# A change to a kernel

A Trainium2 kernel in raw Bass. Each change is traced through the code before it is run; then its result is given, and at the end why.

## The inputs

From the reference program:

~~~python
D_MODEL = 1024
BATCH = 1
SEQ = 256
DEPTH = 2
N_MIXERS = 2
MIX_WIDTH = D_MODEL
MEM_TOKENS = 256
MEM_HEADS = 4
MEM_WIDTH = MIX_WIDTH // 4
MEM_HEAD_DIM = MEM_WIDTH // MEM_HEADS
MAIN_WIDTH = MIX_WIDTH - MEM_WIDTH
ML_HEADS = 4
ML_HEAD_DIM = MAIN_WIDTH // ML_HEADS
ML_CHUNK = 64
CONV_WIDTH = 4
MLA_HEADS = 6
MLA_NOPE = 128
MLA_ROPE = 64
MLA_QK = MLA_NOPE + MLA_ROPE
MLA_V = MAIN_WIDTH // MLA_HEADS
Q_LORA = 384
KV_LORA = 128
ROPE_THETA = 10000.0
Q_BLOCK = 128
D_FF = 3584
N_EXPERTS = 8
TOP_K = 2
EPS = 1e-6
ML_IN = 4 * MAIN_WIDTH + 2 * ML_HEADS + MEM_WIDTH
MLA_IN = Q_LORA + KV_LORA + MLA_ROPE + MEM_WIDTH
kernel_name = "hybrid_mlstm_mla_memory_moe"
_drawn_inputs = setup_inputs
def setup_inputs(seed: int = 0) -> dict:
    key = jax.random.key(seed)
    ks = iter(jax.random.split(key, 48))
    f32 = jnp.float32
    nrm = lambda shape, fan_in: jax.random.normal(next(ks), shape, f32) * fan_in ** -0.5
    gain = lambda n: 1.0 + 0.02 * jax.random.normal(next(ks), (n,), f32)
    x = jax.random.normal(next(ks), (BATCH, SEQ, D_MODEL), f32)
    mem = jax.random.normal(next(ks), (BATCH, MEM_TOKENS, D_MODEL), f32)
    offset = jax.random.randint(next(ks), (BATCH, 1), 0, 1024, dtype=jnp.int32)
    positions = offset + jnp.arange(SEQ, dtype=jnp.int32)[None, :]
    return {
        "x": x, "mem": mem, "positions": positions,
        "mem_norm": gain(D_MODEL), "w_mem_kv": nrm((D_MODEL, 2 * MEM_WIDTH), D_MODEL),
        "ln_mix0": gain(D_MODEL), "w_in0": nrm((D_MODEL, ML_IN), D_MODEL),
        "conv_w0": nrm((CONV_WIDTH, 2 * MAIN_WIDTH), CONV_WIDTH),
        "b_i0": 0.1 * jax.random.normal(next(ks), (ML_HEADS,), f32),
        "b_f0": 3.0 + 0.1 * jax.random.normal(next(ks), (ML_HEADS,), f32),
        "h_norm0": gain(ML_HEAD_DIM), "mq_norm0": gain(MEM_HEAD_DIM), "mk_norm0": gain(MEM_HEAD_DIM),
        "w_out0": nrm((MIX_WIDTH, D_MODEL), MIX_WIDTH),
        "ln_ffn0": gain(D_MODEL), "w_gate0": nrm((D_MODEL, D_FF), D_MODEL),
        "w_up0": nrm((D_MODEL, D_FF), D_MODEL), "w_down0": nrm((D_FF, D_MODEL), D_FF),
        "ln_mix1": gain(D_MODEL), "w_in1": nrm((D_MODEL, MLA_IN), D_MODEL),
        "cq_norm1": gain(Q_LORA), "ckv_norm1": gain(KV_LORA),
        "w_uq1": nrm((Q_LORA, MLA_HEADS * MLA_QK), Q_LORA),
        "w_ukv1": nrm((KV_LORA, MLA_HEADS * (MLA_NOPE + MLA_V)), KV_LORA),
        "q_norm1": gain(MLA_QK), "k_norm1": gain(MLA_QK),
        "mq_norm1": gain(MEM_HEAD_DIM), "mk_norm1": gain(MEM_HEAD_DIM),
        "w_out1": nrm((MIX_WIDTH, D_MODEL), MIX_WIDTH),
        "ln_ffn1": gain(D_MODEL), "w_router1": nrm((D_MODEL, N_EXPERTS), D_MODEL),
        "we_gate1": nrm((N_EXPERTS, D_MODEL, D_FF), D_MODEL),
        "we_up1": nrm((N_EXPERTS, D_MODEL, D_FF), D_MODEL),
        "we_down1": nrm((N_EXPERTS, D_FF, D_MODEL), D_FF),
    }
def setup_inputs(seed=0):
    import zlib
    import numpy as np
    out = dict(_drawn_inputs(seed))
    spreads = {}
    factors = {'mem_norm': 3.296,
     'b_i0': 64.0,
     'mq_norm0': 8.0,
     'mk_norm0': 4.388,
     'ln_mix1': 3.004,
     'cq_norm1': 4.691,
     'ckv_norm1': 3.122,
     'q_norm1': 2.763,
     'k_norm1': 4.873,
     'mq_norm1': 8.0,
     'mk_norm1': 8.0,
     'ln_ffn1': 4.959}
    for name, (base, spread) in spreads.items():
        noise = np.random.default_rng([zlib.crc32(name.encode()), seed]).standard_normal(out[name].shape)
        drawn = base * np.exp(spread * noise) if base else spread * noise
        out[name] = __import__('jax').numpy.asarray(drawn.astype(out[name].dtype))
    for name, factor in factors.items():
        out[name] = (out[name] * factor).astype(out[name].dtype)
    return out
~~~

## The kernel

This version passes the check below. Parts that the changes do not touch are left out, as marked.

~~~python
from contextlib import ExitStack
import concourse.bass as bass
from concourse import mybir
F32 = mybir.dt.float32
F32R = mybir.dt.float32r
I32 = mybir.dt.int32
ALU = mybir.AluOpType
ACT = mybir.ActivationFunctionType
AX = mybir.AxisListType.X
P = 128
EPS = 1e-6
ROPE_THETA = 10000.0
# ... lines 13 to 32 left out
):
    _, S, D = x.shape
    TB = S // P
    KD = D // P
    MH = 4
    MEMW = w_mem_kv.shape[1] // 2
    MD = MEMW // MH
# ... lines 40 to 45 left out
    NOPE = 128
    ROPE = MD
    HALF = ROPE // 2
    QKD = q_norm1.shape[0]
    AH = w_uq1.shape[1] // QKD
    VD = MAIN // AH
    QL = w_uq1.shape[0]
# ... lines 53 to 60 left out
    with ExitStack() as ctx:
        sem_of = {}
        def sem(name):
            if name not in sem_of:
                sem_of[name] = ctx.enter_context(nc.semaphore(name))
            return sem_of[name]
        def sb(name, shape, dt=F32, scope=ctx):
            return scope.enter_context(nc.sbuf_tensor(name, shape, dt))
        B = [ctx.enter_context(nc.psum_tensor(f"bank{i}", [P, 512], F32)) for i in range(8)]
# ... lines 70 to 75 left out
        xr = sb("xr", [P, TB, D])
# ... lines 77 to 79 left out
        before = sb("before", [P, P])
        negmask = sb("negmask", [P, 3, P])
        iota = sb("iota", [P, P])
# ... lines 83 to 92 left out
        q_cs = sb("q_cs", [P, TB, 2, 2, HALF])
        kmT = sb("kmT", [P, 2, S])
        vm = sb("vm", [P, TB, MEMW])
        small = sb("small", [P, 64])
        msmall = sb("msmall", [P, 4, TB * MH])
# ... lines 98 to 103 left out
        G = {name: a for name, (a, _) in rows.items()}
# ... lines 105 to 109 left out
        stat = sb("stat", [P, 5, 40])
# ... lines 111 to 127 left out
        with part:
            c1 = sb("c1", [P, TB, QL + P], scope=part)
            c2 = sb("c2", [P, TB, ROPE + MEMW], scope=part)
            qS = sb("qS", [P, TB, AH, QKD], scope=part)
            kS = sb("kS", [P, TB, AH, NOPE], scope=part)
            vS = sb("vS", [P, TB, AH, VD], scope=part)
            rotq = sb("rotq", [P, TB, AH, ROPE], scope=part)
            rotk = sb("rotk", [P, TB, AH, ROPE], scope=part)
            kr = sb("kr", [P, 4, TB, ROPE], scope=part)
            scr = sb("scr", [P, AH, 384], scope=part)
            qT = sb("qT", [P, AH, S], scope=part)
            kT = sb("kT", [P, AH, S], scope=part)
            qrT = sb("qrT", [P, AH // 2, S], scope=part)
            krT = sb("krT", [P, AH // 2, S], scope=part)
# ... lines 142 to 173 left out
        flat3 = lambda t: t.rearrange("p a b -> p (a b)")
        pT = flat(qS[:, :, :, :]).rearrange("p (h c) -> p h c", h=AH)
        mem_rows = (flat3(decay[:, :, :])[:, 0:D], late[:, :])
        kmTs_0, kmTs_1 = km[:, :, :], c1[:, 0, :].rearrange("p (a s) -> p a s", a=2)
        pm = lambda t, hd: flat3(xr[:, :, :])[:, (t * MH + hd) * S:(t * MH + hd + 1) * S]
        by_block = lambda ap: ap.rearrange("p (t s) -> p t s", t=TB)
        pmT_0 = lambda hd: by_block(flat3(og[:, :, :])[:, hd * 512:(hd + 1) * 512] if hd < 3 else late[:, 0:512])
        pmT_1 = lambda hd: xr[:, :, hd * S:(hd + 1) * S]
# ... lines 182 to 210 left out
        C_OUT1 = C_IN1 + len(chunks)
# ... lines 212 to 238 left out
        N_EARLY = 2 * KD
        N_ROW_DMAS = len(rows) - len(EARLY) + 2 + 4 + 1
        TILE_OUT0, TILE_IN1, TILE_OUT1 = 5, 7, 15
# ... lines 242 to 252 stand in the diff
        tile_bank = lambda t, tb: B[4 + 2 * (t % 2) + tb]
        def copied(t):
            return t + 1 if t <= TILE_OUT0 else t
# ... lines 256 to 259 left out
        def _(sp):
# ... lines 261 to 270 left out
            def small_rows():
                n_dma = 0
                sp.wait_ge(sem("pool_step"), 1)
# ... lines 274 to 279 left out
                for g, vec in ((G_QN, q_norm1), (G_KN, k_norm1)):
                    sp.dma_start(gain_rows[g:g + 1, :], vec.rearrange("(o n) -> o n", o=1)[:, 0:NOPE]).then_inc(
                        sem("rows_here"), 16)
                    n_dma += 1
                for g, vec in ((G_MQ[0], mq_norm0), (G_MQ[1], mq_norm1), (G_MK[0], mk_norm0), (G_MK[1], mk_norm1)):
                    sp.dma_start(gain_rows[g:g + 1, :].rearrange("o (r d) -> o r d", r=2),
                                 vec.rearrange("(o r d) -> o r d", o=1, r=1).to_broadcast([1, 2, MD])).then_inc(
# ... lines 287 to 300 left out
                def step(c, f, last=None, more=more):
                    for w in (gate, up):
                        for j in range(2):
                            fetch(c, UP, w(j, f), more)
                            c += 1
                    if last is not None:
                        for j in range(2):
                            fetch(c, DOWN, down(j, last), more)
                            c += 1
# ... lines 310 to 314 left out
            for c, src in straight.items():
                if c < C_FFN:
                    if c != C_MEM:
                        fetch(c, sizes[c], src)
                    if c == RAW_SLOTS - 1:
                        small_rows()
                        sp.dma_start(qrope_bc[:, :], q_norm1[NOPE:QKD].partition_broadcast(P)).then_inc(
                            sem("tables_here"), 16)
                        sp.dma_start(krope_bc[:, :], k_norm1[NOPE:QKD].partition_broadcast(P)).then_inc(
# ... lines 324 to 365 left out
        def _(pool):
            n = 0
            def step(ins):
                nonlocal n
                n += 1
                ins.then_inc(sem("pool_step"), 1)
            def fill(t, value, pattern, base, cm, op, other):
                step(pool.memset(t, value))
                pool.wait_ge(sem("pool_step"), n)
# ... lines 375 to 379 left out
            pool.wait_ge(sem("pool_step"), n)
# ... lines 381 to 387 left out
            pool.wait_ge(sem("pool_step"), n)
# ... lines 389 to 399 left out
            pool.wait_ge(sem("pool_step"), n)
            pool.memset(small[:, 0:2], 0.0).then_inc(sem("consts_ready"), 1)
            def turn_halves(src, dst, t1, t2, c, s):
# ... lines 403 to 405 left out
                pool.wait_ge(sem("pool_step"), n)
                step(pool.tensor_tensor(dst[:, :, 0:HALF], t1, t2, ALU.subtract))
                pool.wait_ge(sem("pool_step"), n)
                step(pool.tensor_tensor(t1, b, c, ALU.mult))
                step(pool.tensor_tensor(t2, a, s, ALU.mult))
                pool.wait_ge(sem("pool_step"), n)
                return pool.tensor_tensor(dst[:, :, HALF:ROPE], t1, t2, ALU.add)
            pool.wait_ge(sem("tables_here"), 16 * 4)
            pool.wait_ge(sem("rope_ready"), 2)
            pool.wait_ge(sem("tile_evacuated"), copied(TILE_IN1 + 1))
            pool.tensor_tensor(kr[:, 0], k_r, k_r, ALU.mult).then_inc(sem("kr_squared"), 1)
            step(pool.tensor_tensor(kr[:, 1], k_r, krope_bc[:, :].unsqueeze(1).to_broadcast([P, TB, ROPE]), ALU.mult))
# ... lines 418 to 435 stand in the diff
            pool.dma_start(tokens(h_rows), h[:, :, :]).then_inc(sem("h_rows_here"), 16)
            pool.memset(y_out[:, :], 0.0).then_inc(sem("y_cleared"), 1)
            pool.wait_ge(sem("y_cleared"), 1)
# ... lines 439 to 459 left out
        def _(pe):
            def mm(o, a, b, start, stop, **kw):
                return pe.matmul(o, a, b, start=start, stop=stop, skip_group_check=True, **kw)
# ... lines 463 to 517 left out
            def proj(parts, n, ready=None, between=None, rows_first=False, turn_order=(1, 2, 3, 4), inside=None, late=None, behind_first=None):
                t = tiles[0]
                tiles[0] += 1
                if t >= 2:
                    pe.wait_ge(sem("tile_evacuated"), copied(t - 2))
                columns(parts, n, [tile_bank(t, tb) for tb in range(TB)], ready, between, rows_first, turn_order,
                        inside, late, behind_first=behind_first)
            def ukv(i):
                t, c = tiles[0], C_UKV + i
                tiles[0] += 1
                if i < 2:
                    pe.wait_ge(sem("tile_evacuated"), copied(t - 2))
                for half in range(2):
                    pe.wait_ge(lo_ready, 2 * c + half + 1)
                    w = [split_piece(x, c, (2, 256), half) for x in wS]
                    for tb in range(TB):
                        for a, b in TERMS:
                            last = mm(three_banks(t, tb)[:, half * 256:(half + 1) * 256],
                                      xT[a][:, 3, tb * P:(tb + 1) * P], w[b][:, 0, :], (a, b) == (0, 0), (a, b) == TERMS[-1])
                    last.then_inc(piece_used, 1)
# ... lines 538 to 544 stand in the diff
            pe.wait_ge(sem("ident_ready"), 1)
            keep_busy(12, 6)
            for t in range(TB):
                pe.wait_ge(sem(f"mem_here{t}"), 16)
# ... lines 549 to 570 left out
            def gates_turned():
                pe.wait_ge(sem("tile_evacuated"), 1)
# ... lines 573 to 600 left out
            for t in range(4):
# ... lines 602 to 605 left out
                for j in range(2):
# ... lines 607 to 620 left out
                            gates_turned()
                    if (t, j) == (0, 0):
                        rest_turned()
                    if (t, j) == (1, 0):
# ... lines 625 to 634 stand in the diff
                                  kmTs[r, hd // 2, :], True, True)
                    last.then_inc(sem("mem_scores"), 1)
            def mem_turned(layer):
                for hd in range(MH):
                    pe.wait_ge(sem("mem_probs"), MH * layer + hd + 1)
                    for t in range(TB):
                        for mb in range(2):
# ... lines 642 to 653 stand in the diff
            def head_blocks(hd):
                b = QB * (hd // 2)
                if hd % 2 == 0:
                    return (slice(0, P), b), (slice(0, LD - P), b + 1)
                return (slice(LD - P, P), b + 1), (slice(0, P), b + 2)
# ... lines 659 to 668 left out
            def head_sums():
                pe.wait_ge(sem("tile_evacuated"), 3)
                for hd in range(LH):
                    pe.wait_ge(sem("mweights_ready"), hd + 1)
                    bank = B[hd]
                    mm(bank[:, 0:LD + 1], decay[:, hd, 0:P], vA[:, 0, hd, 0:LD + 1], True, True)
                    mm(bank[:, S:S + LD + 1], decay[:, hd, P:S], vA[:, 0, hd, 0:LD + 1], True, False)
                    mm(bank[:, S:S + LD + 1], decay[:, hd, S:S + P], vA[:, 1, hd, 0:LD + 1], False, True).then_inc(
                        sem("mnum_psum"), 1)
            pe.wait_ge(sem("decay_exp"), LH)
# ... lines 679 to 685 stand in the diff
            def block_turned(t):
                pe.wait_ge(sem("rows_added"), t + 1)
                for k in range(KD):
# ... lines 689 to 777 left out
            def c1_turned():
                pe.wait_ge(sem("tile_evacuated"), copied(TILE_IN1))
# ... lines 780 to 784 left out
            pe.wait_ge(sem("tile_evacuated"), copied(TILE_IN1 + 1))
# ... lines 786 to 793 left out
            def heads_turned(src, b, dst):
                for hd in (2 * b, 2 * b + 1):
                    for t in range(TB):
                        last = pe.transpose(dst[:, (hd % 2) * S + t * P:(hd % 2) * S + (t + 1) * P],
                                            src[:, t, hd, 0:NOPE], ident[:, :])
                last.then_inc(sem("headsT_psum"), 1)
            def pair_turned(src, j, dst):
                for t in range(TB):
# ... lines 802 to 820 stand in the diff
                for t in range(TB):
                    dst = bank[:, 0:P] if t == 0 else bank[:, P:P + S]
                    q, k = slice(t * P, (t + 1) * P), slice(0, (t + 1) * P)
                    mm(dst, qT[:, hd, q], kT[:, hd, k], True, False)
                    last = mm(dst, qrT[r, hd // 2, q], krT[r, hd // 2, k], False, True)
                last.then_inc(sem("scores_psum"), 1)
            def probs_turned(hd):
                pe.wait_ge(sem("probs_ready"), hd + 1)
                for i in range(3):
                    last = pe.transpose(B[4 + hd % 4][:, i * P:(i + 1) * P], scr[:, hd, i * P:(i + 1) * P], ident[:, :])
                last.then_inc(sem("pT_psum"), 1)
            def values(hd):
                pe.wait_ge(sem("pT_ready"), hd + 1)
                bank, c = B[(2, 3, 0)[hd // 2]], (hd % 2) * S
                mm(bank[:, c:c + P], vS[:, 0, hd, :], pT[:, hd, 0:P], True, True)
                mm(bank[:, c + P:c + S], vS[:, 0, hd, :], pT[:, hd, P:S], True, False)
                last = mm(bank[:, c + P:c + S], vS[:, 1, hd, :], pT[:, hd, S:S + P], False, True)
                if hd % 2:
                    last.then_inc(sem("xT_psum"), 1)
            def mem_rows_turned():
                for kk in range(2):
                    for t in range(TB):
# ... lines 843 to 873 stand in the diff
            probs_turned(4)
            values(3)
            values(4)
            probs_turned(5)
            proj(full(C_OUT1, 512), 512, ready=22, turn_order=(2, 3, 4, 1), behind_first=lambda: values(5))
            proj(full(C_OUT1 + 2, 512), 512, rows_first=True)
# ... lines 880 to 899 left out
            mm(B[5][:, 2 * NE:3 * NE], ones[:, :], mask[:, 1, :], False, True).then_inc(sem("slots_psum"), 1)
# ... lines 901 to 913 left out
            def turn_next(u):
                pe.wait_ge(sem("onehot_ready"), u + 2)
                pe.wait_ge(sem("turned"), u + 1)
# ... lines 917 to 1046 left out
        def _(act):
            steps = [0]
            def step(ins):
                steps[0] += 1
                ins.then_inc(sem("act_step"), 1)
            def settle():
                act.wait_ge(sem("act_step"), steps[0])
# ... lines 1054 to 1063 left out
            def splits_to(p):
                while done[0] <= p:
                    split_high(done[0], shape_of(done[0] // 2))
                    done[0] += 1
# ... lines 1068 to 1081 left out
            def high_T(nk, base, gain, bank0=0, after=None, k0=0):
                for b in range(nk // 2):
# ... lines 1084 to 1086 left out
                    for kk in range(2):
                        k = 2 * b + kk
                        ins = act.activation(xT_hi[:, k0 + k, :], B[bank0 + b][:, kk * S:(kk + 1) * S], ACT.Copy,
                                             scale=1.0 if gain is None else gains[:, gain + k:gain + k + 1])
# ... lines 1091 to 1093 left out
            act.wait_ge(sem("pool_step"), 1)
# ... lines 1095 to 1127 left out
            ins.then_inc(sem("tile_evacuated"), 1)
            def qk_out(t):
# ... lines 1130 to 1136 left out
                for q in range(QB):
                    b = QB * t + q
                    w = (TAPS - 1) * QKB + b
                    ins = act.activation(qkT[:, b, :], B[2 * (t % 2) + q // 2][:, (q % 2) * S:(q % 2 + 1) * S], ACT.Copy,
                                         scale=convw[:, w:w + 1])
# ... lines 1142 to 1168 left out
            def mem_exps(layer):
                act.wait_ge(sem("mem_bias"), layer + 1)
                for hd in range(MH):
                    for t in range(TB):
                        c = t * MH + hd
                        ins = act.activation(pm(t, hd), B[hd][:, t * S:(t + 1) * S], ACT.Exp,
                                             bias=msmall[:, 1, c:c + 1], scale=msmall[:, 0, c:c + 1],
                                             accum_out=msmall[:, 2, c:c + 1])
                    ins.then_inc(sem("mem_probs"), 1)
            def mem_turned(layer, pmT):
                for hd in range(MH):
                    act.wait_ge(sem("mem_pT_psum"), MH * layer + hd + 1)
                    act.activation(pmT(hd), by_block(B[hd][:, :]), ACT.Copy).then_inc(sem("mem_pT"), 1)
# ... lines 1182 to 1186 left out
                ins.then_inc(sem("tile_evacuated"), 1)
# ... lines 1188 to 1196 left out
                    ins.then_inc(sem("tile_evacuated" if tb else "gate_first"), 1)
# ... lines 1198 to 1225 left out
            def half_sumsq(t, half):
                r = slice(half * 512, (half + 1) * 512)
                sumsq(h[:, t, r], 2 * t + half, xr[:, t, r]).then_inc(sem("sumsq_ready"), 1)
            act.wait_ge(sem("tile_evacuated"), copied(TILE_OUT0))
            for t in range(TB):
                half_sumsq(t, 0)
            for t in range(TB):
                act.wait_ge(sem("rows_added"), t + 1)
                half_sumsq(t, 1)
                for b in range(2):
                    act.wait_ge(sem("xT_psum"), 12 + 2 * t + b + 1)
                    for kk in range(4):
                        k = 4 * b + kk
                        ins = act.activation(xT_hi[:, k, t * P:(t + 1) * P], B[2 * t + b][:, kk * P:(kk + 1) * P], ACT.Copy,
                                             scale=gains[:, G["ffn0"] + k:G["ffn0"] + k + 1])
                    ins.then_inc(sem("xT_hi_ready"), 1)
            rows_added[0] = TB
            def silu_gate(c, more, n):
# ... lines 1244 to 1246 left out
                for tb in range(TB):
                    ins = act.activation(silu_g[:, tb * FC:(tb + 1) * FC], B[tb][:, :], ACT.Silu,
                                         scale=stat[:, 4, 36 + tb:37 + tb])
# ... lines 1250 to 1287 left out
            for tb in range(TB):
                ins = act.activation(c1[:, tb, :], tile_bank(TILE_IN1, tb)[:, :], ACT.Copy,
                                     scale=stat[:, 4, 36 + tb:37 + tb])
            ins.then_inc(sem("tile_evacuated"), 1)
            act.wait_ge(sem("tile_evacuated"), copied(TILE_IN1))
            for n, cols in enumerate((slice(0, QL), slice(QL, QL + P))):
                for tb in range(TB):
                    act.activation(scr[:, 2 * n + tb, 0:cols.stop - cols.start], c1[:, tb, cols],
                                   ACT.Square, accum_out=stat[:, 0, L0 + 2 * n + tb:L0 + 1 + 2 * n + tb]).then_inc(
# ... lines 1297 to 1301 left out
            for tb in range(TB):
                ins = act.activation(c2[:, tb, :], tile_bank(TILE_IN1 + 1, tb)[:, 0:320], ACT.Copy,
                                     scale=stat[:, 4, 36 + tb:37 + tb])
            ins.then_inc(sem("tile_evacuated"), 1)
# ... lines 1306 to 1308 left out
            def ukv_out(i):
                whole(C_UKV + i + 1)
                for part_i, dst in ((0, kS), (1, vS)):
# ... lines 1312 to 1315 left out
                    ins.then_inc(sem("keys_copied" if part_i == 0 else "tile_evacuated"), 1)
            def uq_out(i):
                whole(C_UQ + i + 1)
                for tb in range(TB):
                    ins = act.activation(qS[:, tb, 2 * i:2 * i + 2, :].rearrange("p h d -> p (h d)"),
                                         three_banks(TILE_UQ + i, tb)[:, 0:384], ACT.Copy,
                                         scale=stat[:, 4, L0 + tb:L0 + 1 + tb])
# ... lines 1323 to 1331 stand in the diff
            two = lambda ap: ap.rearrange("p h s -> p (h s)")
            ukv_out(0)
            act.wait_ge(sem("tile_evacuated"), copied(TILE_IN1 + 1))
            act.activation(mq_squares.rearrange("p (t n) -> p t n", t=TB), c2[:, :, ROPE:], ACT.Square).then_inc(
# ... lines 1336 to 1339 left out
            act.activation(qmT[:, :, :].rearrange("p a s -> p (a s)"), B[2][:, :], ACT.Copy).then_inc(sem("qmT_copied"), 1)
            splits_to(2 * C_UQ + 5)
            ukv_out(2)
# ... lines 1343 to 1364 stand in the diff
            def probs_exp(hd):
                act.wait_ge(sem("score_bias"), hd + 1)
                for t in range(TB):
                    c = t * AH + hd
                    part_s = scr[:, hd, 0:P] if t == 0 else scr[:, hd, P:P + S]
# ... lines 1370 to 1381 stand in the diff
            probs_turned(2)
            high_T(2, 22, None, bank0=3, k0=6)
            splits_to(2 * C_OUT1 + 2)
            probs_exp(4)
            probs_turned(3)
# ... lines 1387 to 1395 left out
            act.wait_ge(sem("tile_evacuated"), copied(TILE_OUT1))
            for t in range(TB):
                sumsq(h[:, t, 0:512], 2 * t, xr[:, t, 0:512]).then_inc(sem("sumsq_ready"), 1)
# ... lines 1399 to 1401 left out
            for t in range(TB):
                act.wait_ge(sem("rows_added"), 2 * TB + t + 1)
                sumsq(h[:, t, 512:1024], 2 * t + 1, xr[:, t, 512:1024]).then_inc(sem("sumsq_ready"), 1)
            act.wait_ge(sem("sumsq_ready"), 8 * TB)
            for t in range(TB):
                act.activation(xr[:, t, :], h[:, t, :], ACT.Copy).then_inc(sem("rows_kept"), 1)
            def gathered(u):
                for b in range(2):
                    act.wait_ge(sem("gather_psum"), 2 * u + b + 1)
                    for kk in range(4):
                        k = 4 * b + kk
                        ins = act.activation(xT_hi[:, k, 0:P], B[b][:, kk * P:(kk + 1) * P], ACT.Copy,
                                             scale=gains[:, G["ffn1"] + k:G["ffn1"] + k + 1])
                    ins.then_inc(sem("gather_hi"), 1)
            def e_silu(c, more, n):
# ... lines 1417 to 1419 left out
                act.activation(silu_g[:, 0:FC], B[0][:, :], ACT.Silu, scale=gslot[:, 1:2]).then_inc(sem("esilu_done"), 1)
# ... lines 1421 to 1424 left out
            def keep_gate(u):
                act.wait_ge(sem("slots_known"), u + 1)
                act.activation(gslot[:, :], slot[:, 0:2], ACT.Copy).then_inc(sem("turned"), 1)
            def unit(u, last=False):
# ... lines 1429 to 1432 left out
                act.wait_ge(sem("turned"), u + 1)
# ... lines 1434 to 1466 left out
                for half in range(2):
                    if last and half:
                        act.wait_ge(piece_used, 2 * (C_MOE + FFN_CHUNKS + more))
                    act.activation((ys_hi if last else y_out)[:, half * 512:(half + 1) * 512], B[4 + half][:, :], ACT.Copy,
                                   scale=gslot[:, 0:1]).then_inc(sem("ys_hi" if last else "y_scaled"), 1)
# ... lines 1472 to 1475 left out
            act.activation(rt[:, 8, :, 0:1], rt[:, 7, :, 0:1], ACT.Exp).then_inc(sem("top_exp"), 1)
# ... lines 1477 to 1493 left out
        def _(dve):
            steps = [0]
            def step(ins):
                steps[0] += 1
                ins.then_inc(sem("dve_step"), 1)
            def settle():
                dve.wait_ge(sem("dve_step"), steps[0])
            def chain(ins):
                step(ins)
                settle()
# ... lines 1504 to 1509 left out
            def splits_to(p):
                while done[0] <= p:
                    split_low(done[0], shape_of(done[0] // 2))
                    done[0] += 1
            def variance(n, width, c0=0):
                chain(dve.tensor_scalar(stat[:, 1, c0:c0 + n], stat[:, 0, c0:c0 + n], ROOT_SCALE / width, ROOT_SCALE * EPS,
                                        ALU.mult, ALU.add))
            def rsqrt(n, c0=0):
                v, t, r = stat[:, 1, c0:c0 + n], stat[:, 2, c0:c0 + n], stat[:, 4, c0:c0 + n]
                chain(dve.tensor_scalar(r.bitcast(I32), v.bitcast(I32), -0.5, RSQRT_BITS, ALU.mult, ALU.add))
                chain(dve.tensor_tensor(t, r, r, ALU.mult))
                chain(dve.tensor_tensor(t, t, v, ALU.mult))
                chain(dve.scalar_tensor_tensor(out=t, in0=t, scalar=-10.0 / 3.0, in1=t, op0=ALU.add, op1=ALU.mult))
                chain(dve.scalar_tensor_tensor(out=r, in0=t, scalar=5.0, in1=r, op0=ALU.add, op1=ALU.mult))
                chain(dve.tensor_tensor(t, r, r, ALU.mult))
                chain(dve.scalar_tensor_tensor(out=t, in0=t, scalar=9.0 / 64.0, in1=v, op0=ALU.mult, op1=ALU.mult))
                chain(dve.scalar_tensor_tensor(out=r, in0=t, scalar=-3.0, in1=r, op0=ALU.add, op1=ALU.mult))
# ... lines 1527 to 1581 left out
            dve.wait_ge(sem("tile_evacuated"), 1)
# ... lines 1583 to 1635 left out
            dve.tensor_scalar(kmTs_0, kmT[:, :, :], small[:, 40:41], float(MD) ** -0.5, ALU.mult, ALU.mult).then_inc(
# ... lines 1637 to 1642 left out
            def mem_max(layer):
                for hd in range(MH):
                    dve.wait_ge(sem("mem_scores"), MH * layer + hd + 1)
                    step(dve.tensor_reduce(msmall[:, 3, hd:hd + MH + 1:MH],
                                           B[hd][:, :].rearrange("p (t s) -> p t s", t=TB), AX, ALU.max))
                settle()
                dve.scalar_tensor_tensor(out=msmall[:, 1, :], in0=msmall[:, 3, :], scalar=-1.0, in1=msmall[:, 0, :],
                                         op0=ALU.mult, op1=ALU.mult).then_inc(sem("mem_bias"), 1)
            def mem_out(layer):
                dve.wait_ge(sem("mem_probs"), MH * (layer + 1))
                chain(dve.reciprocal(msmall[:, 3, :], msmall[:, 2, :]))
# ... lines 1654 to 1660 stand in the diff
            splits_to(2 * C_V + 9)
            splits_to(2 * C_V + 11)
            mem_out(0)
# ... lines 1664 to 1695 left out
            def gated(half, t):
                if t:
                    dve.wait_ge(sem("tile_evacuated"), 4 + half)
# ... lines 1699 to 1732 left out
            def rope_tables():
# ... lines 1734 to 1738 left out
                dve.tensor_tensor(q_cs[:, :, 1, 1, :], cos[:, :, :], g1, ALU.mult).then_inc(sem("q_tables"), 1)
            first_rows = [1]
            def add_tile(t, c, half):
# ... lines 1742 to 1751 left out
                if not half:
                    ins.then_inc(sem("tile_evacuated"), 1)
# ... lines 1754 to 1784 left out
            dve.tensor_copy(small[:, 62:63], stat[:, 4, 36:37]).then_inc(sem("ffn_scale"), 1)
# ... lines 1786 to 1819 left out
            for tb in range(TB):
                dve.wait_ge(sem("aT_hi_last"), tb + 1)
                dve.tensor_tensor(xT_lo[:, 0:FB, tb * P:(tb + 1) * P], B[tb][:, :].rearrange("p (q s) -> p q s", q=FB),
                                  F(xT_hi[:, 0:FB, tb * P:(tb + 1) * P]), ALU.subtract).then_inc(sem("aT_last"), 1)
# ... lines 1824 to 1842 left out
            dve.tensor_copy(small[:, 62:63], stat[:, 4, 36:37]).then_inc(sem("mix1_scale"), 1)
# ... lines 1844 to 1848 left out
            dve.tensor_copy(small[:, 62:63], stat[:, 4, L0:L0 + 1]).then_inc(sem("lora_scale"), 1)
# ... lines 1850 to 1854 left out
            dve.tensor_scalar(kmTs_1, kmT[:, :, :], small[:, 61:62], float(MD) ** -0.5, ALU.mult, ALU.mult).then_inc(
                sem("mem_ops_ready"), 1)
            splits_to(2 * C_UQ + 1)
            def key_sums(i):
                dve.wait_ge(sem("keys_copied"), i + 1)
                heads = slice(2 * i, 2 * i + 2)
                sq = k_squares[:, i * 512:(i + 1) * 512].rearrange("p (t h d) -> p t h d", t=TB, h=2)
                chain(dve.tensor_tensor(sq, kS[:, :, heads, :], kS[:, :, heads, :], ALU.mult))
# ... lines 1863 to 1871 stand in the diff
                              ALU.add).then_inc(sem("mq_summed"), 1)
            splits_to(2 * C_UQ + 3)
            key_sums(1)
            dve.wait_ge(sem("kr_squared"), 1)
            step(dve.tensor_reduce(stat[:, 0, 38:40], kr[:, 0], AX, ALU.add))
            splits_to(2 * C_UQ + 5)
            key_sums(2)
# ... lines 1879 to 1886 stand in the diff
            rkv = rk.rearrange("p (t h) -> p t h", t=TB)
            dve.wait_ge(sem("kr_turned"), 1)
            for t in range(TB):
# ... lines 1890 to 1905 stand in the diff
                                       B[(hd + 4) % 8][:, 0:384].rearrange("p (b c) -> p b c", b=3), negmask[:, :, :], ALU.add))
                top = stat[:, 3, 3 * hd:3 * hd + 3]
                chain(dve.tensor_reduce(top, scr[:, hd, :].rearrange("p (b c) -> p b c", b=3), AX, ALU.max))
                chain(dve.tensor_tensor(top[:, 1:2], top[:, 1:2], top[:, 2:3], ALU.max))
                dve.scalar_tensor_tensor(out=small[:, 12 + hd:12 + hd + AH + 1:AH], in0=top[:, 0:2], scalar=-1.0,
                                         in1=small[:, hd:hd + AH + 1:AH], op0=ALU.mult, op1=ALU.mult).then_inc(
                    sem("score_bias"), 1)
            def probs_scaled(hd):
                dve.wait_ge(sem("probs_exp"), hd + 1)
                rs = slice(36 + hd, 36 + hd + AH + 1, AH)
                chain(dve.reciprocal(small[:, rs], small[:, 24 + hd:24 + hd + AH + 1:AH]))
# ... lines 1917 to 1934 stand in the diff
            probs_scaled(4)
            softmax(5)
            low_T(2, 23, None, bank0=2)
            probs_scaled(5)
            low_T(2, 24, None, bank0=3, k0=2)
            splits_to(2 * C_OUT1 + 3)
# ... lines 1941 to 1981 left out
            scale = stat[:, 4, 36:36 + TB]
# ... lines 1983 to 1986 left out
            dve.tensor_tensor(rt[:, 7, :, 0], rt[:, 7, :, 1], scale, ALU.mult).then_inc(sem("top_diff"), 1)
# ... lines 1988 to 2003 left out
            def current(u):
                dve.tensor_copy(cur[:, 0:3, :].unsqueeze(1), tab[:, bass.ds(u, 1), :, :]).then_inc(sem("cur_ready"), 1)
# ... lines 2006 to 2051 left out
                dve.wait_ge(sem("turned"), u + 1)
# ... lines 2053 to 2163 left out
~~~

## The check

Each version is built for the chip and then run in the instruction-level simulator with its race detector on. The run must end, and the outputs must be finite and agree with the reference within bounds. A version can fail by a data race, a semaphore race, a deadlock, NaN or inf, wrong values, a read of memory that it has not written, or a refusal by the build. The simulator fills memory that was never written with NaN and refuses most reads of bytes that still belong to an earlier tile.

## Change 1, to the kernel above

~~~diff
--- before.py
+++ after.py
@@ -242,11 +242,12 @@
         TILE_UKV, TILE_UQ = TILE_IN1 + 2, TILE_IN1 + 5
         H12 = TB * AH
         Q0, MQ0, K0, L0 = 0, H12, H12 + TB * MH, 2 * H12 + TB * MH
-        three_banks = lambda t, tb: B[(6, 4, 0)[(t - TILE_UKV) % 3] + tb]
+        three_banks = lambda t, tb: B[(6, 4, 0, 6, 4, 6)[t - TILE_UKV] + tb]
         q2 = [scr[:, 0:4, :].rearrange("p a b -> p (a b)")[:, i * H12 * ROPE:(i + 1) * H12 * ROPE].rearrange(
             "p (t h a d) -> p t h a d", t=TB, h=AH, a=2) for i in range(2)]
-        q_squares = [flat3(xr[:, :, :])[:, 0:768], flat3(xr[:, :, :])[:, 768:1536],
-                     scr[:, 4:6, :].rearrange("p a b -> p (a b)")]
+        last_pair = scr[:, 4:6, :].rearrange("p a b -> p (a b)")
+        q_squares = [None, (last_pair[:, 0:384], last_pair[:, 384:768]),
+                     (c1[:, 1, 0:384], flat3(c2[:, :, :])[:, 0:384])]
         k_squares = kT[:, :, :].rearrange("p h s -> p (h s)")
         mq_squares = qT[:, :, :].rearrange("p h s -> p (h s)")[:, 0:TB * MEMW]
         k_r = c2[:, :, 0:ROPE]
@@ -418,18 +419,6 @@
             pool.wait_ge(sem("pool_step"), n)
             turn_halves(kr[:, 1], kr[:, 2], kr[:, 3, :, 0:HALF], kr[:, 3, :, HALF:], cos[:, :, :],
                         sin[:, :, :]).then_inc(sem("kr_turned"), 1)
-            pool.wait_ge(sem("q_tables"), 1)
-            for t in range(3):
-                heads = slice(2 * t, 2 * t + 2)
-                pool.wait_ge(sem("tile_evacuated"), copied(TILE_UQ + t))
-                for i in range(2):
-                    for tb in range(TB):
-                        step(pool.tensor_tensor(q2[i][:, tb, heads], qS[:, tb, heads, NOPE:].rearrange(
-                            "p h (a d) -> p h a d", a=2), q_cs[:, tb, i].unsqueeze(1).to_broadcast([P, 2, 2, HALF]), ALU.mult))
-                pool.wait_ge(sem("pool_step"), n)
-                step(pool.tensor_tensor(rotq[:, :, heads, 0:HALF], q2[0][:, :, heads, 0], q2[0][:, :, heads, 1], ALU.subtract))
-                pool.tensor_tensor(rotq[:, :, heads, HALF:ROPE], q2[1][:, :, heads, 0], q2[1][:, :, heads, 1],
-                                   ALU.add).then_inc(sem("q_turned"), 1)
             tokens = lambda rows: rows[0:S, :].rearrange("(b p) d -> p b d", p=P)
             pool.wait_ge(sem("rows_added"), 3 * TB)
             pool.dma_start(tokens(x_rows), h[:, :, :]).then_inc(sem("x_rows_here"), 16)
@@ -538,7 +527,7 @@
             def uq(i):
                 t = tiles[0]
                 tiles[0] += 1
-                pe.wait_ge(sem("tile_evacuated"), copied(t - 3))
+                pe.wait_ge(sem("tile_evacuated"), copied(t - (2 if i == 2 else 3)))
                 columns([(C_UQ + i, (3, 384), range(3))], 384, [three_banks(t, tb) for tb in range(TB)])
             def full(c, n):
                 return [(c, (KD // 2, n), range(0, 4)), (c + 1, (KD // 2, n), range(4, 8))]
@@ -625,10 +614,10 @@
                         keys_turned()
                     if (t, j) == (1, 1):
                         peaks()
-            def mem_scores(layer, kmTs):
+            def mem_scores(layer, kmTs, heads=range(MH)):
                 pe.wait_ge(sem("qk_copied"), 4)
                 pe.wait_ge(sem("mem_ops_ready"), layer + 1)
-                for hd in range(MH):
+                for hd in heads:
                     r = slice(MD * (hd % 2), MD * (hd % 2) + MD)
                     for t in range(TB):
                         last = mm(B[hd][:, t * S:(t + 1) * S], qmT[r, hd // 2, t * P:(t + 1) * P],
@@ -642,12 +631,12 @@
                             last = pe.transpose(B[hd][:, (t * 2 + mb) * P:(t * 2 + mb + 1) * P],
                                                 pm(t, hd)[:, mb * P:(mb + 1) * P], ident[:, :])
                     last.then_inc(sem("mem_pT_psum"), 1)
-            def mem_sums(layer, pmT):
+            def mem_sums(layer, pmT, bank):
                 for hd in range(MH):
                     pe.wait_ge(sem("mem_pT"), MH * layer + hd + 1)
                     for t in range(TB):
                         for mb in range(2):
-                            last = mm(B[0][:, (t * MH + hd) * MD:(t * MH + hd + 1) * MD],
+                            last = mm(bank[:, (t * MH + hd) * MD:(t * MH + hd + 1) * MD],
                                       pmT(hd)[:, t, mb * P:(mb + 1) * P],
                                       vm[:, mb, hd * MD:(hd + 1) * MD], mb == 0, mb == 1)
                 last.then_inc(sem("mem_out_psum"), 1)
@@ -679,7 +668,7 @@
             proj(full(C_V, 384), 384, between=lambda: mem_scores(0, kmTs_0))
             pe.wait_ge(sem("kmT_ready"), 1)
             proj(full(C_V + 2, 384), 384, between=lambda: mem_turned(0))
-            mem_sums(0, pmT_0)
+            mem_sums(0, pmT_0, B[0])
             proj(full(C_V + 4, 384), 384, between=head_scores, late=head_sums)
             proj(full(C_V + 6, 384), 384, rows_first=True)
             transpose_rows(lambda t, k: y[:, t, k * P:(k + 1) * P], KD, after=("y_ready", 0))
@@ -802,19 +791,22 @@
                     last = pe.transpose(dst[:, t * P:(t + 1) * P],
                                         src[:, t, 2 * j:2 * j + 2, :].rearrange("p h d -> p (h d)"), ident[:, :])
                 return last
-            pe.wait_ge(sem("tile_evacuated"), copied(TILE_UQ))
+            pe.wait_ge(sem("qmT_copied"), 1)
+            pe.wait_ge(sem("tile_evacuated"), copied(TILE_UQ + 1))
             heads_turned(qS, 0, B[3])
-            pe.wait_ge(sem("qmT_copied"), 1)
+            heads_turned(qS, 1, B[2])
+            mem_scores(1, kmTs_1, (0, 1))
             pe.wait_ge(sem("k_ready"), 1)
-            heads_turned(kS, 0, B[2])
-            pe.wait_ge(sem("tile_evacuated"), copied(TILE_UQ + 1))
-            pair_turned(rotk, 0, B[5][:, 0:S])
-            pair_turned(rotk, 1, B[5][:, S:2 * S]).then_inc(sem("headsT_psum"), 1)
-            pe.wait_ge(sem("q_turned"), 2)
-            pair_turned(rotq, 0, B[4][:, 0:S])
-            pair_turned(rotq, 1, B[4][:, S:2 * S]).then_inc(sem("headsT_psum"), 1)
-            heads_turned(qS, 1, B[7])
-            heads_turned(kS, 1, B[6])
+            heads_turned(kS, 0, B[4])
+            heads_turned(kS, 1, B[5])
+            pe.wait_ge(sem("tile_evacuated"), copied(TILE_UQ + 2))
+            pair_turned(rotk, 0, B[6][:, 0:S])
+            pair_turned(rotk, 1, B[6][:, S:2 * S]).then_inc(sem("headsT_psum"), 1)
+            pe.wait_ge(sem("headsT_ready"), 2)
+            mem_scores(1, kmTs_1, (2, 3))
+            pe.wait_ge(sem("q_turned"), 1)
+            pair_turned(rotq, 0, B[7][:, 0:S])
+            pair_turned(rotq, 1, B[7][:, S:2 * S]).then_inc(sem("headsT_psum"), 1)
             def scores(hd):
                 bank = B[(hd + 4) % 8]
                 r = slice(ROPE * (hd % 2), ROPE * (hd % 2) + ROPE)
@@ -843,31 +835,30 @@
                         last = pe.transpose(B[3][:, kk * S + t * P:kk * S + (t + 1) * P],
                                             y[:, t, MAIN + kk * P:MAIN + (kk + 1) * P], ident[:, :])
                 last.then_inc(sem("xT_psum"), 1)
-            pe.wait_ge(sem("headsT_ready"), 4)
+            pe.wait_ge(sem("headsT_ready"), 6)
             scores(0)
             scores(1)
+            scores(2)
+            mem_turned(1)
+            scores(3)
+            for hd in range(MH):
+                pe.wait_ge(sem("mem_pT"), MH + hd + 1)
             heads_turned(kS, 2, B[2])
-            pe.wait_ge(sem("tile_evacuated"), copied(TILE_UQ + 2))
             heads_turned(qS, 2, B[3])
-            pe.wait_ge(sem("q_turned"), 3)
+            pe.wait_ge(sem("q_turned"), 2)
             pair_turned(rotk, 2, B[0][:, 0:S])
             pair_turned(rotq, 2, B[0][:, S:2 * S]).then_inc(sem("headsT_psum"), 1)
-            pe.wait_ge(sem("headsT_ready"), 6)
-            scores(2)
+            mem_sums(1, pmT_1, B[1])
+            probs_turned(0)
             pe.wait_ge(sem("headsT_ready"), 10)
-            mem_scores(1, kmTs_1)
-            scores(3)
-            probs_turned(0)
-            mem_turned(1)
+            scores(4)
+            values(0)
             probs_turned(1)
-            mem_sums(1, pmT_1)
-            values(0)
             values(1)
             pe.wait_ge(sem("mem_added"), 2)
-            scores(4)
+            scores(5)
             mem_rows_turned()
             probs_turned(2)
-            scores(5)
             probs_turned(3)
             pe.wait_ge(sem("xT_ready"), 23)
             values(2)
@@ -1323,9 +1314,15 @@
                 ins.then_inc(sem("tile_evacuated"), 1)
             def q_squared(i):
                 act.wait_ge(sem("tile_evacuated"), copied(TILE_UQ + i))
-                act.activation(q_squares[i].rearrange("p (t n) -> p t n", t=TB),
-                               qS[:, :, 2 * i:2 * i + 2, :].rearrange("p t h d -> p t (h d)"), ACT.Square).then_inc(
-                    sem("q_squared"), 1)
+                for tb in range(TB):
+                    if i == 0:
+                        for hd in (0, 1):
+                            ins = act.activation(last_pair[:, (2 * tb + hd) * QKD:(2 * tb + hd + 1) * QKD], qS[:, tb, hd, :],
+                                                 ACT.Square, accum_out=stat[:, 0, Q0 + tb * AH + hd:Q0 + tb * AH + hd + 1])
+                    else:
+                        ins = act.activation(q_squares[i][tb], qS[:, tb, 2 * i:2 * i + 2, :].rearrange("p h d -> p (h d)"),
+                                             ACT.Square)
+                ins.then_inc(sem("q_squared"), 1)
             def turned(dst, src, n, **kw):
                 act.wait_ge(sem("headsT_psum"), n)
                 act.activation(dst, src, ACT.Copy, **kw).then_inc(sem("headsT_ready"), 1)
@@ -1343,22 +1340,22 @@
             uq_out(0)
             q_squared(0)
             uq_out(1)
-            q_squared(1)
-            act.activation(small[:, 63:64], iota[:, 0:1], ACT.Exp)
             uq_out(2)
             act.wait_ge(sem("mq_summed"), 1)
             turned(two(qT[:, 0:2, :]), B[3][:, :], 1, scale=small[:, 60:61])
-            turned(two(kT[:, 0:2, :]), B[2][:, :], 2)
-            turned(two(krT[:, 0:2, :]), B[5][:, :], 3)
-            turned(two(qrT[:, 0:2, :]), B[4][:, :], 4)
+            turned(two(qT[:, 2:4, :]), B[2][:, :], 2, scale=small[:, 60:61])
+            turned(two(kT[:, 0:2, :]), B[4][:, :], 3)
+            turned(two(kT[:, 2:4, :]), B[5][:, :], 4)
+            turned(two(krT[:, 0:2, :]), B[6][:, :], 5)
+            q_squared(1)
+            turned(two(qrT[:, 0:2, :]), B[7][:, :], 6)
+            act.activation(small[:, 63:64], iota[:, 0:1], ACT.Exp)
             q_squared(2)
-            turned(two(qT[:, 2:4, :]), B[7][:, :], 5, scale=small[:, 60:61])
-            turned(two(kT[:, 2:4, :]), B[6][:, :], 6)
-            splits_to(2 * C_OUT1)
-            turned(two(kT[:, 4:6, :]), B[2][:, :], 7)
-            turned(two(qT[:, 4:6, :]), B[3][:, :], 8, scale=small[:, 60:61])
-            turned(krT[:, 2, :], B[0][:, 0:S], 9)
-            turned(qrT[:, 2, :], B[0][:, S:2 * S], 9)
+            def last_pair_turned():
+                turned(two(kT[:, 4:6, :]), B[2][:, :], 7)
+                turned(two(qT[:, 4:6, :]), B[3][:, :], 8, scale=small[:, 60:61])
+                turned(krT[:, 2, :], B[0][:, 0:S], 9)
+                turned(qrT[:, 2, :], B[0][:, S:2 * S], 9)
             def probs_turned(hd):
                 act.wait_ge(sem("pT_psum"), hd + 1)
                 act.activation(pT[:, hd, :], B[4 + hd % 4][:, 0:384], ACT.Copy).then_inc(sem("pT_ready"), 1)
@@ -1370,12 +1367,14 @@
                     ins = act.activation(part_s, part_s, ACT.Exp, bias=small[:, 12 + c:13 + c], scale=small[:, c:c + 1],
                                          accum_out=small[:, 24 + c:25 + c])
                 ins.then_inc(sem("probs_exp"), 1)
+            mem_exps(1)
+            mem_turned(1, pmT_1)
             probs_exp(0)
+            last_pair_turned()
             probs_exp(1)
-            mem_exps(1)
             probs_turned(0)
-            mem_turned(1, pmT_1)
             probs_exp(2)
+            splits_to(2 * C_OUT1)
             probs_turned(1)
             splits_to(2 * C_OUT1 + 1)
             probs_exp(3)
@@ -1654,7 +1653,7 @@
                 dve.wait_ge(sem("mem_out_psum"), layer + 1)
                 dve.tensor_tensor(
                     y[:, :, MAIN:].rearrange("p t (h d) -> p t h d", h=MH),
-                    B[0][:, :].rearrange("p (t h d) -> p t h d", t=TB, h=MH),
+                    B[layer][:, :].rearrange("p (t h d) -> p t h d", t=TB, h=MH),
                     msmall[:, 3, :].rearrange("p (t h) -> p t h", t=TB).unsqueeze(3).to_broadcast([P, TB, MH, MD]),
                     ALU.mult).then_inc(sem("mem_added"), 1)
             mem_max(0)
@@ -1863,9 +1862,22 @@
                 step(dve.tensor_reduce(stat[:, 0, K0:K0 + H12].rearrange("p (t h) -> p t h", t=TB)[:, :, heads], sq, AX, ALU.add))
             def query_sums(i):
                 dve.wait_ge(sem("q_squared"), i + 1)
-                step(dve.tensor_reduce(
-                    stat[:, 0, Q0:Q0 + H12].rearrange("p (t h) -> p t h", t=TB)[:, :, 2 * i:2 * i + 2],
-                    q_squares[i].rearrange("p (t h d) -> p t h d", t=TB, h=2), AX, ALU.add))
+                if i > 0:
+                    for tb in range(TB):
+                        c = Q0 + tb * AH + 2 * i
+                        step(dve.tensor_reduce(stat[:, 0, c:c + 2], q_squares[i][tb].rearrange("p (h d) -> p h d", h=2), AX,
+                                               ALU.add))
+            q2_last = [c1[:, 1, i * 256:(i + 1) * 256].rearrange("p (t h a d) -> p t h a d", t=TB, h=2, a=2) for i in range(2)]
+            def queries_rotated(heads, halves):
+                n = heads.stop - heads.start
+                for i in range(2):
+                    for tb in range(TB):
+                        step(dve.tensor_tensor(halves[i][:, tb], qS[:, tb, heads, NOPE:].rearrange(
+                            "p h (a d) -> p h a d", a=2), q_cs[:, tb, i].unsqueeze(1).to_broadcast([P, n, 2, HALF]), ALU.mult))
+                settle()
+                step(dve.tensor_tensor(rotq[:, :, heads, 0:HALF], halves[0][:, :, :, 0], halves[0][:, :, :, 1], ALU.subtract))
+                dve.tensor_tensor(rotq[:, :, heads, HALF:ROPE], halves[1][:, :, :, 0], halves[1][:, :, :, 1],
+                                  ALU.add).then_inc(sem("q_turned"), 1)
             key_sums(0)
             dve.wait_ge(sem("mq_squared"), 1)
             dve.tensor_reduce(stat[:, 0, MQ0:MQ0 + TB * MH], mq_squares.rearrange("p (n d) -> p n d", n=TB * MH), AX,
@@ -1879,8 +1891,10 @@
             settle()
             kss = stat[:, 0, K0:K0 + H12].rearrange("p (t h) -> p t h", t=TB)
             chain(dve.tensor_tensor(kss, kss, stat[:, 0, 38:40].unsqueeze(2).to_broadcast([P, TB, AH]), ALU.add))
+            dve.wait_ge(sem("mq_summed"), 1)
+            variance(TB * MH, MD, MQ0)
             variance(H12, QKD, K0)
-            rsqrt(H12, K0)
+            rsqrt(TB * MH + H12, MQ0)
             rk = stat[:, 4, K0:K0 + H12]
             kv = kS[:, :, :, :].rearrange("p t h d -> p (t h) d")
             step(dve.tensor_tensor(kv, kv, rk.unsqueeze(2).to_broadcast([P, H12, NOPE]), ALU.mult))
@@ -1890,16 +1904,17 @@
                 ins = dve.tensor_tensor(rotk[:, t], kr[:, 2, t, :].unsqueeze(1).to_broadcast([P, AH, ROPE]),
                                         rkv[:, t].unsqueeze(2).to_broadcast([P, AH, ROPE]), ALU.mult)
             ins.then_inc(sem("k_ready"), 1)
+            dve.wait_ge(sem("q_tables"), 1)
+            dve.wait_ge(sem("tile_evacuated"), copied(TILE_UQ + 1))
+            queries_rotated(slice(0, 4), [v[:, :, 0:4] for v in q2])
+            chain(dve.tensor_copy(msmall[:, 0, :], stat[:, 4, MQ0:MQ0 + TB * MH]))
+            mem_max(1)
             for i in range(3):
                 query_sums(i)
             settle()
-            dve.wait_ge(sem("mq_summed"), 1)
             variance(H12, QKD, Q0)
-            variance(TB * MH, MD, MQ0)
-            rsqrt(H12 + TB * MH, Q0)
-            step(dve.tensor_copy(msmall[:, 0, :], stat[:, 4, MQ0:MQ0 + TB * MH]))
+            rsqrt(H12, Q0)
             chain(dve.tensor_scalar(small[:, 0:H12], stat[:, 4, Q0:Q0 + H12], float(QKD) ** -0.5, None, ALU.mult))
-            splits_to(2 * C_OUT1)
             def softmax(hd):
                 dve.wait_ge(sem("scores_psum"), hd + 1)
                 chain(dve.tensor_tensor(scr[:, hd, :].rearrange("p (b c) -> p b c", b=3),
@@ -1917,18 +1932,18 @@
                 step(dve.tensor_scalar(scr[:, hd, 0:P], scr[:, hd, 0:P], small[:, 36 + hd:37 + hd], None, ALU.mult))
                 dve.tensor_scalar(scr[:, hd, P:P + S], scr[:, hd, P:P + S], small[:, 36 + AH + hd:37 + AH + hd], None,
                                   ALU.mult).then_inc(sem("probs_ready"), 1)
-            dve.wait_ge(sem("q_turned"), 3)
             softmax(0)
             softmax(1)
+            queries_rotated(slice(4, 6), q2_last)
             probs_scaled(0)
-            mem_max(1)
+            softmax(2)
             probs_scaled(1)
-            softmax(2)
             softmax(3)
-            splits_to(2 * C_OUT1 + 1)
             probs_scaled(2)
             mem_out(1)
+            splits_to(2 * C_OUT1)
             probs_scaled(3)
+            splits_to(2 * C_OUT1 + 1)
             softmax(4)
             low_T(2, 22, None, bank0=3, k0=6)
             splits_to(2 * C_OUT1 + 2)
~~~

### Trace

1. Hunks in order.
 - Tables: `three_banks` becomes a six-entry list; `q_squares` moves from `xr` and scr[:,4:6] to `last_pair` (scr[:,4:6]), `c1[:,1]` and `c2`.
 - Pool: the rotation of queries is removed, with its waits on `q_tables` and `tile_evacuated`.
 - PE `uq`: the third tile waits for t-2.
 - PE `mem_scores` takes heads; `mem_sums` takes a bank (B[0] for layer 0, B[1] for layer 1).
 - PE tail: transposes, scores and memory attention are reordered over B0–B7.
 - ACT: `q_squared` gets an accumulator form for i=0; the `turned` order changes; `last_pair_turned` is new; the exps are reordered.
 - DVE: `mem_out` reads B[layer]; `query_sums`, `queries_rotated`, two rsqrt ranges and the softmax order change.

2. Tile banks. TILE_UKV=9 and TILE_UQ=12. Tiles 9, 10, 11 use B6/7, B4/5, B0/1; tiles 12, 13, 14 use B6/7, B4/5, B6/7. Does tile 14 overwrite tile 12? `copied(t - (2 if i == 2 else 3))` gives 12, and `copied(12)` is 12, which counts tile 12's evacuation. Tiles 12 and 13 wait for 9 and 10, the previous users of their banks. This closes.

3. Square buffers. Tile i=0 writes (2*tb+hd)*192, ending at 768, the size of scr[:,4:6]. Tile i=1 reuses those bytes on ACT; the i=0 squares are never read, since DVE uses only the accumulators stat[:,0,0:12]. Column Q0+tb*6+hd agrees with the `(t h)` layout. DVE reads the i=1 squares after `q_squared` 2, and softmax(4) and softmax(5) overwrite them later on DVE. The ACT squares in scr[:,0:4] come before `lora_scale`, which the uq path already needs.

4. i=2 writes c1[:,1,0:384] and the first 384 words of c2, that is c2[:,0,0:320] and c2[:,1,0:64]. Does Pool still read `k_r`? Its products precede `kr_turned`; DVE waits for that before `k_ready`; PE waits for `k_ready` before headsT_psum 3; ACT passes turned 3 before `q_squared(2)`. The PE turns of the memory query precede `qmT_copied`, which ACT itself issues. kmTs_1 lies in c1[:,0], disjoint.

5. `queries_rotated`. For heads 0:4, the `q2` views are [P,2,4,2,32] inside scr[:,0:4] (2*768=1536 words). For heads 4:6, `q2_last` is 2*256=512 words of c1[:,1]. The latter overlaps q_squares[2][0], which `query_sums(2)` reads and `settle()` closes before `softmax`. The products are stepped and settled before the subtract and add. Tiles 12 and 13 are covered by `copied(TILE_UQ + 1)`; tile 14 by q_squared 3. All operands are SBUF on legal shapes, starting at partition 0. `q_tables` is now waited on by its own producer engine, after the increment. The last add is not stepped, but its only outside reader waits on `q_turned`, and softmax overwrites its inputs later on the same in-order Vector queue, with many settled instructions between.

6. `pT` aliases qS: pT[hd] is tb=hd//3, heads 2*(hd%3) and the next. Could pT[2] overwrite heads 4,5 before their rotation? ACT `probs_turned(2)` follows pT_psum 3, which follows probs_ready 3, issued by DVE after `queries_rotated(slice(4, 6))`. PE's `heads_turned(qS, 2, ...)` also precedes that pT_psum. pT[0] and pT[1] need heads 0–3, rotated and transposed earlier.

7. Rsqrt ranges. MQ0=12, K0=20, L0=32. `rsqrt(TB * MH + H12, MQ0)` covers 12..32 and leaves the ACT scales at 32, 33, 36, 37 alone; both variances cover it. The later `rsqrt(H12, Q0)` covers 0..12. msmall[:,0] is chained before `mem_max(1)`.

8. First PE banks. qS0 goes to B3 and qS1 to B2 after `qmT_copied`, which frees B2. mem_scores heads 0,1 go to B0, B1; tile 11 there is evacuated, since count 13 was awaited. kS0, kS1 go to B4, B5 (tile 13 gone). rotk goes to B6 after count 14. Heads 2,3 enter B2, B3 after headsT_ready 2. rotq goes to B7. headsT_psum runs 1..6 as ACT's `turned` expects; the sources B3, B2, B4, B5, B6, B7 match. qT[:,0:2] aliases mq_squares, closed by `mq_summed`; kT aliases k_squares, closed by `k_ready`.

9. Can this stretch deadlock? ACT turned 1 and 2 need PE's qS turns and `mq_summed`. DVE `mem_max(1)` waits for mem_scores 5..8; the last pair needs headsT_ready 2. `query_sums(2)` needs q_squared 3, which ACT issues before `mem_exps(1)`; its psum 6 needs q_turned 1, issued by DVE before `mem_max(1)`. No cycle.

10. Scores 0–3 use B4–B7 after headsT_ready 6, which frees all four. `mem_turned(1)` overwrites B[hd] after mem_probs; DVE's maxima precede mem_bias, and ACT's exps precede mem_probs. pmT_1(hd) covers xr[:,t,hd*256:...], the same bytes as pm(t,hd), and ACT writes it after PE's transposes. `mem_pT` is awaited to 8 before kS2, qS2 and the rot pairs enter B2, B3, B0. Those rot pairs need q_turned 2: DVE reaches it after softmax(1), which needs scores_psum 2 only. ACT's `last_pair_turned` after `probs_exp(0)` therefore proceeds.

11. Tail. mem_sums(1) writes B1 after mem_pT 8; DVE reads `B[layer]`, also B1, so the banks agree, and layer 0 stays on B0. scores(4) enters B0 after headsT_ready 10, which includes both turned-9 copies. values(0), values(1) use B2 after turned 7. scores(5) enters B1 after `mem_added` 2. mem_rows uses B3 after turned 8. probs_turned(0..3) use B4..B7, each after the softmax that read its scores. probs_turned(4) and (5) reuse B4 and B5 after pT_ready 1 and 2, through values(0) and values(1).

12. Second deadlock check. mem_added 2 needs DVE past probs_scaled(2): probs_exp 3, from ACT after probs_turned(0), needs pT_psum 1, which PE issues before that wait. probs_scaled(1) needs probs_exp 2, after last_pair_turned, whose PE inputs come earlier still. DVE `splits_to(2 * C_OUT1)` follows ACT's, issued before ACT's probs_turned(1). The bodies of the splits are left out; only the OUT1 projection after this point uses those pieces, and all UQ pieces are consumed by then. xT_psum keeps its order: values(1), then mem rows.

13. Semaphore owners: `q_turned` is now only DVE's, 2 increments against waits 1 and 2; headsT_ready, mem_pT and mem_probs are ACT's only. Pool's removed waits guarded only its removed work.

14. Weighing. No fault was found. The riskiest new access is ACT's square into c2 over Pool's `k_r`, closed by `kr_turned` through `k_ready` and headsT_psum 3; next is scores(5) in B1, closed by `mem_added` 2. The left-out split and transpose lines remain a small risk. The forecast is a pass.

Verdict before the run: it passes the check (chance of passing: 84 in 100).

### Result

The version passed the check. It also gave the right result on a Trainium2 chip.

## Why change 1 passed

A near version failed with a data race:

~~~text
RaceCondition: Single-core race (core 0)
WRITE(scr) without proper synchronization with prior op WRITE(scr) which is Activation instruction #373, but this WRITE is only synchronized with Activation instructions through #359.
Prior Instruction I-5682 : ACT Activation out=[dt.float32@scr_set+128:[[2304, 128], [1, 256]], dt.float32@small_set+30:[[64, 128], [1, 1]]] in=[dt.float32@scr_set+128:[[2304, 128], [1, 256]], dt.float32@small_set+18:[[64, 128], [1, 1]], dt.float32@small_set+6:[[64, 128], [1, 1]], 0] func=ActivationFunctionType.Exp  update:S[probs_exp]++1
[cut]
~~~

From that version to this one:

~~~diff
--- before.py
+++ after.py
@@ -1868,13 +1868,14 @@
                         step(dve.tensor_reduce(stat[:, 0, c:c + 2], q_squares[i][tb].rearrange("p (h d) -> p h d", h=2), AX,
                                                ALU.add))
-            def queries_rotated(heads):
+            q2_last = [c1[:, 1, i * 256:(i + 1) * 256].rearrange("p (t h a d) -> p t h a d", t=TB, h=2, a=2) for i in range(2)]
+            def queries_rotated(heads, halves):
                 n = heads.stop - heads.start
                 for i in range(2):
                     for tb in range(TB):
-                        step(dve.tensor_tensor(q2[i][:, tb, heads], qS[:, tb, heads, NOPE:].rearrange(
+                        step(dve.tensor_tensor(halves[i][:, tb], qS[:, tb, heads, NOPE:].rearrange(
                             "p h (a d) -> p h a d", a=2), q_cs[:, tb, i].unsqueeze(1).to_broadcast([P, n, 2, HALF]), ALU.mult))
                 settle()
-                step(dve.tensor_tensor(rotq[:, :, heads, 0:HALF], q2[0][:, :, heads, 0], q2[0][:, :, heads, 1], ALU.subtract))
-                dve.tensor_tensor(rotq[:, :, heads, HALF:ROPE], q2[1][:, :, heads, 0], q2[1][:, :, heads, 1],
+                step(dve.tensor_tensor(rotq[:, :, heads, 0:HALF], halves[0][:, :, :, 0], halves[0][:, :, :, 1], ALU.subtract))
+                dve.tensor_tensor(rotq[:, :, heads, HALF:ROPE], halves[1][:, :, :, 0], halves[1][:, :, :, 1],
                                   ALU.add).then_inc(sem("q_turned"), 1)
             key_sums(0)
@@ -1906,5 +1907,5 @@
             dve.wait_ge(sem("q_tables"), 1)
             dve.wait_ge(sem("tile_evacuated"), copied(TILE_UQ + 1))
-            queries_rotated(slice(0, 4))
+            queries_rotated(slice(0, 4), [v[:, :, 0:4] for v in q2])
             chain(dve.tensor_copy(msmall[:, 0, :], stat[:, 4, MQ0:MQ0 + TB * MH]))
             mem_max(1)
@@ -1934,5 +1935,5 @@
             softmax(0)
             softmax(1)
-            queries_rotated(slice(4, 6))
+            queries_rotated(slice(4, 6), q2_last)
             probs_scaled(0)
             softmax(2)
~~~

The easiest break is the scratch for rotating heads 4 and 5, which runs after `softmax(0)` and `softmax(1)`. By then `scr` holds live scores. The line that keeps it right is `q2_last = [c1[:, 1, i * 256:(i + 1) * 256]...`. It moves the products to 512 words of `c1[:,1]`, whose last square is read by `query_sums(2)` and settled before any softmax.

The near version wrote `q2[i][:, tb, heads]` with heads 4:6. In `q2` a token block is 384 words and a head 64, so `q2[0]`, tb 0, covers words 256 to 383 of `scr`: the third block of `scr[:,0]`. The message's prior write is the Exp of `probs_exp(0)`, t=1: 256 words from 128 (words 128 to 383), bias at `small` 18 = 12 + 6. DVE waits for `probs_exp` only in `probs_scaled(0)`, after the rotation, so nothing orders the two writes. The message as printed, which is cut, does not name the later one; likely it is the first `tensor_tensor` multiply.

The rule comes from the message and the code: two engines' writes to the same bytes need a wait between them. Even if ordered, the products would have replaced scores or probabilities still needed. Heads 0:4 may stay in `q2`, because that call precedes every softmax.

The trace in hindsight. The forecast was right. Step 5 decided it: it placed `q2_last` in `c1[:,1]`, counted 512 words, and closed the overlap with `q_squares[2][0]` by `settle()`. It did not say that the old place, `scr`, would be live under `probs_exp(0)`, and step 14 ranked the `c2` square and B1 as riskiest instead, so the near fault was not named.

Recounted: MQ0=12, K0=20, L0=32; tiles 12 to 14; `pT[2]` on heads 4 and 5 of block 0; headsT_ready 6 and 10; banks of scores 0 to 5. 

Step 12 rested on left-out split bodies. The run settles that doubt, and the deadlock questions of steps 9 and 12.

To carry over. When a computation moves from one engine to a later point in another engine's order, list what its scratch buffer holds at that point, and check each overlapping write by the other engines against a wait that comes before it, not after.
